# A change to a kernel

A Trainium2 kernel in raw Bass. Each change is traced through the code before it is run; then its result is given, and at the end why.

## The inputs

From the reference program:

~~~python
D_MODEL = 1024
BATCH = 1
SEQ = 256
DEPTH = 2
CHUNK = 64
N_BRANCH = 4
BR_WIDTH = D_MODEL // 4
POOL_WINDOWS = (2, 4, 8, 16)
POOL_GROUPS = len(POOL_WINDOWS)
POOL_GW = BR_WIDTH // POOL_GROUPS
DIFF_HEADS = 4
DIFF_QK_DIM = BR_WIDTH // (2 * DIFF_HEADS)
DIFF_V_DIM = 2 * DIFF_QK_DIM
ROPE_THETA = 10000.0
Q_BLOCK = 128
CONV_WIDTH = 31
SGU_LEN = 128
SGU_GROUPS = 4
SGU_GW = BR_WIDTH // SGU_GROUPS
D_FF = 2816
N_EXPERTS = 8
TOP_K = 2
D_FF_EXPERT = 3584
N_DENSE = (DEPTH + 1) // 2
N_MOE = DEPTH // 2
EPS = 1e-6
NEG_INF = -1e30
IN_A = BR_WIDTH
IN_Q = DIFF_HEADS * 2 * DIFF_QK_DIM
IN_K = DIFF_HEADS * 2 * DIFF_QK_DIM
IN_V = DIFF_HEADS * DIFF_V_DIM
IN_C = 2 * BR_WIDTH
IN_D = 2 * BR_WIDTH
D_IN = IN_A + IN_Q + IN_K + IN_V + IN_C + IN_D
kernel_name = "hybrid_gated_pool_diffattn_conv_sgu_moe"
~~~

The reference program's inputs, by name, type and shape:

~~~text
x: float32 [1, 256, 1024]
norm1_g: float32 [2, 1024]
w_in: float32 [2, 1024, 2048]
w_gate: float32 [2, 1024, 4096]
b_gate: float32 [2, 4096]
w_branch: float32 [2, 4, 256, 1024]
w_out: float32 [2, 1024, 1024]
pool_w: float32 [2, 4, 64, 64]
pool_scale: float32 [2, 256]
attn_qn_g: float32 [2, 32]
attn_kn_g: float32 [2, 32]
lam_q1: float32 [2, 32]
lam_k1: float32 [2, 32]
lam_q2: float32 [2, 32]
lam_k2: float32 [2, 32]
attn_subln_g: float32 [2, 64]
conv_w: float32 [2, 31, 256]
conv_b: float32 [2, 256]
conv_ln_g: float32 [2, 256]
conv_ln_b: float32 [2, 256]
sgu_ln_g: float32 [2, 256]
sgu_ln_b: float32 [2, 256]
sgu_w: float32 [2, 4, 128, 128]
sgu_b: float32 [2, 4, 128]
norm2_g: float32 [2, 1024]
ffn_w1: float32 [1, 1024, 2816]
ffn_w3: float32 [1, 1024, 2816]
ffn_w2: float32 [1, 2816, 1024]
moe_router: float32 [1, 1024, 8]
moe_w1: float32 [1, 8, 1024, 3584]
moe_w3: float32 [1, 8, 1024, 3584]
moe_w2: float32 [1, 8, 3584, 1024]
~~~

## The kernel

This version passes the check below. Parts that the changes do not touch are left out, as marked.

~~~python
import math
from contextlib import ExitStack
import numpy as np
import concourse.bass as bass
from concourse import mybir
F32 = mybir.dt.float32
F32R = mybir.dt.float32r
I32 = mybir.dt.int32
ALU = mybir.AluOpType
ACT = mybir.ActivationFunctionType
AX = mybir.AxisListType.X
P = 128
D = 1024
T = 256
TT = T // P
KT = D // P
L = 2
# ... lines 18 to 20 left out
QK = 32
# ... lines 22 to 29 left out
E = 8
US = 256
S_DENSE = FF // US
SLOTS = 3
# ... lines 34 to 36 left out
CAP = 128
MU = 512
S_MOE = FE // MU
STEPS = E * S_MOE
HALF = 1024
AHEAD = 6
SMALL = (1, 3, 5, 7)
HEAD = 2
LEAD = 2
FEW = 64
# ... lines 47 to 59 left out
PC_BG, PC_PS, PC_CB, PC_CG, PC_CBB, PC_CW = 0, 32, 34, 36, 38, 40
PC = PC_CW + 2 * TAPS
C_ID, C_TRI, C_COS, C_SIN, C_INV, C_IOTA = 0, 128, 256, 288, 320, 832
C_WANT = C_IOTA + 128
C_TOK = C_WANT + 8
# ... lines 65 to 169 left out
SEQ = step_order()
LAST = {p: SEQ.index((p, S_MOE - 1)) for p in range(E)}
def is_few(i):
    return SEQ[i][0] in SMALL
# ... lines 174 to 190 left out
def trunk_kernel(nc, x, norm1_g, w_in, w_gate, b_gate, w_branch, w_out, pool_w, pool_scale,
# ... lines 192 to 197 left out
    with ExitStack() as ctx:
        def sb(name, shape, dt=F32):
            return ctx.enter_context(nc.sbuf_tensor(name, shape, dt))
        def sem(name):
            return ctx.enter_context(nc.semaphore(name))
        bank = [ctx.enter_context(nc.psum_tensor(f"bank{b}", [P, 512], F32)) for b in range(8)]
        ring = sb("ring", [P, SLOTS, 2048])
        x_tok = sb("x_tok", [P, TT, D])
        shared8k = sb("shared8k", [P, 2048])
        xn = shared8k[:, :].rearrange("p (t d) -> p t d", t=TT)
        sc1 = shared8k[:, :].rearrange("p (m k) -> p m k", m=MAPS)
        merged = shared8k[:, :].rearrange("p (k t) -> p k t", k=KT)
        h_hi = sb("h_hi", [P, KT, T], F32R)
# ... lines 211 to 240 left out
        ident = const[:, C_ID:C_ID + P]
# ... lines 242 to 303 left out
        y_slot = [mix(D), ring[:, SLOTS - 1, 0:D]]
        y_low = ring[:, SLOTS - 1, D:2 * D]
        picks = mix(2, TT, CAP)
# ... lines 307 to 312 left out
        iota = const[:, C_IOTA:C_IOTA + CAP]
        want = const[:, C_WANT:C_WANT + E]
        token = const[:, C_TOK:C_TOK + TT]
        tie = const[:, C_TIE:C_TIE + E]
        ones = sb("ones", [P, P])
        fold = sb("fold", [P, FEW])
# ... lines 319 to 321 left out
        most = sb("most", [P, 1])
        most_i = sb("most_i", [P, 1], I32)
        perm_i = sb("perm_i", [P, E], I32)
        chosen_p = sb("chosen_p", [P, TT, E + 2])
# ... lines 326 to 333 stand in the diff
        order = scratch[0][:, 16:16 + E]
        last_small = scratch[0][:, 32:32 + E]
        perm = scratch[0][:, 48:48 + E]
        more = scratch[1][:, 0:E * E].rearrange("p (a b) -> p a b", a=E)
# ... lines 338 to 369 left out
        gathered = sem("gathered")
        hg_hi = sem("hg_hi")
        hg_ready = sem("hg_ready")
        ys_copied = sem("ys_copied")
        x_added = sem("x_added")
        x_stored = sem("x_stored")
        of_token_ready = sem("of_token_ready")
        of_slot_ready = sem("of_slot_ready")
        of_slot_copied = sem("of_slot_copied")
# ... lines 379 to 384 stand in the diff
        acc_unit_used = sem("acc_unit_used")
        x_loaded = [sem(f"x{t}_loaded") for t in range(TT)]
        ident_ones = sem("ident_ones")
        ident_set = sem("ident_set")
# ... lines 389 to 414 left out
        xn_ready = sem("xn_ready")
# ... lines 416 to 446 left out
        sent = sem("sent")
# ... lines 448 to 455 left out
        pick_ready = sem("pick_ready")
# ... lines 457 to 468 left out
        def signals(ins, sems, key):
            ins.then_inc(sems[plan.jobs[key][0]], 1)
# ... lines 471 to 483 left out
        def split_hi(m):
# ... lines 485 to 487 left out
            nc.scalar.activation(w_hi[:, m % HI, :], raw, ACT.Copy).then_inc(hi_ready[m % HI], 1)
# ... lines 489 to 496 left out
        def split_first_hi():
            nc.scalar.wait_ge(first_loaded, 16)
            nc.scalar.activation(w_hi[:, 0, EARLY], ring[:, 0, EARLY], ACT.Copy).then_inc(first_hi, 1)
        def split_rest_hi():
            raw = wait_raw(nc.scalar, 0)
            nc.scalar.activation(w_hi[:, 0, LATE], raw[:, LATE], ACT.Copy).then_inc(hi_ready[0], 1)
# ... lines 503 to 556 left out
        def expert_drams(key, expert):
            kind, i, j = key
            e, s = SEQ[i]
            at = bass.ds(expert(e), 1)
# ... lines 561 to 566 left out
        def _(sp):
            def wait_freed(n):
                if n in plan.split:
                    wait_lo(sp, plan.split[n])
                else:
                    wait_used(sp, n)
            for t in range(TT):
                sp.dma_start(x_tok[:, t, :], x[0, P * t:P * t + P, :]).then_inc(x_loaded[t], 16)
            units = len(plan.units)
            for n in range(units):
                if n >= SLOTS:
                    wait_freed(n - SLOTS)
                if n == 0:
                    sp.dma_start(ring[:, 0, EARLY], drams(plan.units[0][0])[:, EARLY]).then_inc(first_loaded, 16)
                    sp.dma_start(ring[:, 0, LATE], drams(plan.units[0][0])[:, LATE]).then_inc(loaded[0], 16)
                    continue
                sp.dma_start(ring[:, n % SLOTS, :], drams(plan.units[n][0])).then_inc(loaded[n % SLOTS], 16)
                if n == 2:
                    sp.dma_start(const[:, P:C_N], table[:, P:C_N]).then_inc(const_loaded, 16)
                    sp.dma_start(par_rows[PC_CW:PC, :, :], conv_w.rearrange("l t (h p) -> (t h) l p", p=P)).then_inc(rows_loaded, 16)
                    for c0, c, rows in ((PC_BG, 32, b_gate), (PC_PS, 2, pool_scale), (PC_CB, 2, conv_b), (PC_CG, 2, conv_ln_g),
                                        (PC_CBB, 2, conv_ln_b)):
                        sp.dma_start(par_rows[c0:c0 + c, :, :], rows.rearrange("l (k p) -> k l p", p=P)).then_inc(rows_loaded, 16)
            sp.wait_ge(merged_ready, 4 * L)
            sp.dma_start(g_row, norm2_g[L - 1, :].partition_broadcast(P)).then_inc(g_row_loaded, 16)
            values = {0: HEAD}
            def expert(e):
                if e not in values:
                    sp.wait_ge(perm_ready, 1)
                    values[e] = sp.value_load(perm_i[0:1, e:e + 1], min_val=0, max_val=E - 1)
                return values[e]
            for n, key in enumerate(ex.loads):
                j = n % RAW
                if n == RAW:
# ... lines 601 to 606 stand in the diff
                            sp.wait_ge(half_used, m + 1)
                        else:
                            wait_half_lo(sp, m)
                elif j >= MORE:
                    wait_freed(max(u for u in range(units) if u % SLOTS == j - MORE))
                sp.dma_start(raw_of(n), expert_drams(key, expert)).then_inc(raw_loaded[j], 16)
            sp.wait_ge(x_stored, 16 * TT)
        @block.gpsimd
        def _(pool):
            pool.memset(ident, 1.0).then_inc(ident_ones, 1)
            pool.wait_ge(ident_ones, 1)
            for sign in (1, -1):
                ins = pool.affine_select(out=ident, in_=ident, compare_op=ALU.is_ge, fill=0.0, base=0, pattern=[[-sign, P]],
                                         channel_multiplier=sign)
                if sign == 1:
                    ins.then_inc(ident_ones, 1)
                    pool.wait_ge(ident_ones, 2)
                else:
                    ins.then_inc(ident_set, 1)
# ... lines 626 to 631 left out
            for dst, src in ((qkg[:, :, 0, :], attn_qn_g), (qkg[:, :, 1, :], attn_kn_g),
# ... lines 633 to 635 left out
                pool.dma_start(dst, src.partition_broadcast(P)).then_inc(attn_loaded, 16)
            for l in range(L):
                pool.dma_start(ws[:, l, :, :], sgu_w[l].rearrange("g t s -> t g s")).then_inc(ws_loaded, 16)
            for dst, src in ((slg[:, :, :], sgu_ln_g), (slb[:, :, :], sgu_ln_b)):
                pool.dma_start(dst, src.partition_broadcast(P)).then_inc(bcast_loaded, 16)
# ... lines 641 to 645 left out
                h = 64 * (g % 2)
                pool.dma_start(pool_bd[h:h + 64, :, g // 2, h:h + 64], pool_w[:, g].rearrange("l c d -> c l d")).then_inc(bd_loaded, 16)
            pool.dma_start(router[:, :, :], moe_router[0].rearrange("(k p) e -> p k e", p=P)).then_inc(bcast_loaded, 16)
            pool.wait_ge(ws_loaded, 16 * L)
# ... lines 650 to 657 stand in the diff
                    pool.wait_ge(y_whole, e // 2 + 1)
# ... lines 659 to 665 stand in the diff
        def _(pe):
            def transposes(key, pairs):
                wait_free(pe, key)
                for o, i in pairs:
                    n = i.shape[0]
                    last = pe.transpose(o, i, ident[0:n, 0:n])
                signals(last, ready, key)
            def norm_transposes(l, which):
                for t in range(TT):
                    for j in range(4):
                        if j % 2 == 0:
                            pe.wait_ge(xn_ready, 2 * TT * (2 * l + (which == "n2")) + 2 * t + j // 2 + 1)
                        if t == 0:
                            wait_free(pe, (which, l, j))
                        for k in (2 * j, 2 * j + 1):
                            last = pe.transpose(bank_of((which, l, j))[:, T * (k % 2) + P * t:T * (k % 2) + P * t + P],
                                                xn[:, t, P * k:P * k + P], ident)
# ... lines 683 to 688 left out
            def feat_unit(key, ukey, k_guard=None):
                w, wl = parts(pe, ukey, "p (k c) -> p k c", KT)
                wait_free(pe, key)
                for c in range(2):
                    for k in range(KT):
                        if k_guard and c == 0 and k % 2 == 0:
                            wait_drained(pe, (*k_guard, k // 2))
                        cols = slice(P * c, P * c + P)
# ... lines 697 to 717 left out
            def acc_unit(ukey, ykey, lhs, first, final):
# ... lines 719 to 723 left out
                for t in range(TT):
                    for n in range(2):
                        b = 2 * t + n
                        cols = slice(512 * n, 512 * n + 512)
# ... lines 728 to 749 left out
            def scores(l, qb):
# ... lines 751 to 753 left out
                for c in range(CT):
                    for b in range(4):
                        rows = slice(QK * b, QK * b + QK)
# ... lines 757 to 835 left out
            def branch(l, n, i):
                pe.wait_ge(y_ready, 4 * l + n + 1)
                w, wl = parts(pe, ("branch", l, i), "p (k d) -> p k d", CT)
                for q in range(4):
                    key = ("br", l, i, q)
                    wait_free(pe, key)
                    for half in range(2):
                        cols = slice(P * (2 * q + half), P * (2 * q + half) + P)
# ... lines 844 to 931 left out
            def inner_few(kind, i, toks, b, gathers=None):
                for q in range(4):
                    if gathers is not None and q == 2:
                        pe.wait_ge(hg_ready, 2 * gathers + 2)
# ... lines 936 to 960 left out
            def inner(kind, i, tiles, rank, gathers=None):
                for q in range(4):
                    if gathers is not None and q == 2:
                        pe.wait_ge(hg_ready, 2 * gathers + 2)
                    outs = [(h_hi[:, 2 * q + k, toks], h_lo[:, 2 * q + k, toks], slice(MU * k, MU * k + MU), bank[b][:, :])
# ... lines 966 to 968 left out
            def outer(i, acts, rank, first, final, amid=None):
                for c in range(4):
                    if c == 2 and amid:
                        amid()
                    outs = [(hi, lo, slice(512 * n, 512 * n + 512), bank[b + n][:, :]) for hi, lo, b in acts(c) for n in range(2)]
                    m = ex.first[("w2", i, 0)] + c
                    half(m, rank(m), outs, lambda x: first and c == 0, lambda x: final and c == 3)
            def gather(e, c, b):
                pick = picks[:, e % 2, :, :]
                if c == 0:
                    pe.wait_ge(pick_ready, e + 1)
                for j in range(4):
                    k = 4 * c + j
                    for t in range(TT):
# ... lines 983 to 991 stand in the diff
                if i >= 1:
                    pe.wait_ge(act_done, i)
                for c in range(4):
                    hidden = sil[:, i % 2, P * c:P * c + P]
                    if is_few(i):
                        last = pe.matmul(bank[2][:, P * c:P * c + FEW], hidden, fold[:, :], start=True, stop=True)
                    else:
                        last = pe.transpose(bank[2][:, P * c:P * c + P], hidden, ident)
                last.then_inc(turned, 1)
            def last_outer():
                m0 = ex.first[("w2", STEPS - 1, 0)]
                for n in range(2):
                    for c in range(4):
# ... lines 1005 to 1009 left out
                        both = act_hi[:, (STEPS - 1) % 2, CAP * c:CAP * c + CAP]
# ... lines 1011 to 1013 left out
            def gathered_experts():
                for i in range(STEPS + 1):
                    coming = entering(i)
                    if i < STEPS:
                        e, s = SEQ[i]
                        tile = slice(CAP * (e % 2), CAP * (e % 2) + CAP)
                        if s == 0:
                            pe.wait_ge(hg_ready, 2 * e + 1)
# ... lines 1022 to 1026 left out
                            inner("h1", i, [(tile, 4)], ex.rank.get, e if s == 0 else None)
                    if 1 <= i < STEPS:
                        turn_hidden(i - 1)
                    if coming is not None:
# ... lines 1031 to 1038 stand in the diff
                        else:
# ... lines 1040 to 1054 stand in the diff
                        if s == 0 and d >= 2:
                            pe.wait_ge(ys_copied if is_few(i - 1) else y_whole, d // 2)
                        amid = (lambda: turn_hidden(STEPS - 1)) if i == STEPS - 1 else None
                        if i == STEPS:
# ... lines 1059 to 1061 left out
                        else:
                            outer(i - 1, lambda c: [(act_hi[:, (i - 1) % 2, CAP * c:CAP * c + CAP],
                                                     act_lo[:, (i - 1) % 2, CAP * c:CAP * c + CAP], 0)], ex.rank.get,
                                  s == 0, s == S_MOE - 1, amid)
            def all_tokens():
                tiles = [slice(P * t, P * t + P) for t in range(TT)]
                for i in range(STEPS + 1):
                    if i >= 1:
                        pe.wait_ge(prod_done, i)
# ... lines 1071 to 1076 stand in the diff
                        inner("h1", i, [(tiles[t], 4 + t) for t in range(TT)], int)
                        inner("h3", i, [(tiles[t], 6 + t) for t in range(TT)], int)
                    if i >= 1:
                        if i >= 2:
# ... lines 1081 to 1083 left out
            for c in range(2):
                gather(0, c, 5 + 2 * c)
# ... lines 1086 to 1089 left out
            with pe.If(most_tokens < CAP + 1):
# ... lines 1091 to 1094 left out
        def _(act_e):
            steps = [0]
            def step(ins):
                steps[0] += 1
                ins.then_inc(act_step, 1)
                act_e.wait_ge(act_step, steps[0])
            fn = act_e.activation
            done = [0]
# ... lines 1103 to 1108 left out
            for c0, src in ((0, norm1_g), (KT, norm2_g)):
                act_e.dma_start(gain_rows[c0:c0 + KT, :, :], src.rearrange("l (k p) -> k l p", p=P)).then_inc(gains_loaded, 16)
# ... lines 1111 to 1115 left out
            def norm(l, which):
# ... lines 1117 to 1124 left out
                for t in range(TT):
                    if n == 0:
                        act_e.wait_ge(x_loaded[t], 16)
                        step(fn(squares, x_tok[:, t, :], ACT.Square, accum_out=ssq[:, t, 0:1]))
                        fn(rms[:, t:t + 1], ssq[:, t, 0:1], ACT.Sqrt, scale=1.0 / D, bias=eps[:, :]).then_inc(rms_ready, 1)
# ... lines 1130 to 1136 left out
                    fn(rms[:, t:t + 1], ssq[:, t, 1:2], ACT.Sqrt, scale=1.0 / D, bias=rms0[:, t:t + 1]).then_inc(rms_ready, 1)
# ... lines 1138 to 1143 left out
                if n == 3:
                    act_e.wait_ge(bcast_loaded, 16 * BCASTS)
                    fn(router_hi[:, :, 0:E], router[:, :, :], ACT.Copy).then_inc(router_split_hi, 1)
# ... lines 1147 to 1155 left out
            def hooks(l, g):
# ... lines 1157 to 1161 left out
                if g == 1:
                    wait_ready(act_e, ("pool", l))
                    for c in range(CT):
                        last = fn(yT[0][:, c, :], bank_of(("pool", l))[:, T * c:T * c + T], ACT.Copy,
                                  scale=par[:, l, PC_PS + c:PC_PS + c + 1])
# ... lines 1167 to 1181 left out
                if g == 9:
# ... lines 1183 to 1185 left out
                    fn(orms[:, :], oss[:, :], ACT.Sqrt, scale=1.0 / VD, bias=eps[:, :]).then_inc(o_rooted, 1)
# ... lines 1187 to 1212 left out
            def y_hi(l, n):
# ... lines 1214 to 1224 left out
                fn(act_hi[:, n % 2, :], yT[i].rearrange("p c t -> p (c t)"), ACT.Copy).then_inc(y_hi_ready, 1)
            def m_hi(l, u):
# ... lines 1227 to 1231 left out
                fn(act_hi[:, (u + 1) % 2, :], merged_of(u), ACT.Copy).then_inc(m_hi_ready, 1)
            act_e.wait_ge(eps_set, 1)
            for l in range(L):
                norm(l, "n1")
                for w in IN_ORDER:
                    key = (w, l)
                    if w in ("q", "k"):
                        copy_out(key, qk_raw[:, :, int(w == "k"), :])
                        if w == "k":
# ... lines 1241 to 1245 left out
                            fn(qk_rms[:, :], qk_ss[:, :], ACT.Sqrt, scale=1.0 / QK, bias=eps[:, :]).then_inc(qk_rooted, 1)
# ... lines 1247 to 1273 left out
                fn(zrms[:, :], zss[:, :], ACT.Sqrt, scale=1.0 / BR, bias=eps[:, :]).then_inc(z_rooted, 1)
# ... lines 1275 to 1312 left out
            def gathered_hi(e, c, b):
                act_e.wait_ge(gathered, 2 * e + c + 1)
# ... lines 1315 to 1318 left out
                fn(h_hi[:, 4 * c:4 * c + 4, CAP * (e % 2):CAP * (e % 2) + n],
                   bank[b][:, :].rearrange("p (k n) -> p k n", k=4)[:, :, 0:n], ACT.Copy).then_inc(hg_hi, 1)
            def act_high(i):
                act_e.wait_ge(turned, i + 1)
                if is_few(i):
                    fn(act_hi[:, i % 2, :].rearrange("p (c n) -> p c n", c=4)[:, :, 0:FEW],
                       bank[2][:, :].rearrange("p (c n) -> p c n", c=4)[:, :, 0:FEW], ACT.Copy).then_inc(acth_done, 1)
                else:
                    fn(act_hi[:, i % 2, :], bank[2][:, :], ACT.Copy).then_inc(acth_done, 1)
            def gathered_experts():
                gathered_hi(0, 0, 5)
                gathered_hi(0, 1, 7)
                for u in range(ex.halves):
                    kind, i, j = ex.loads[u // 2]
                    done = (kind, j, u % 2)
                    if done == ("h1", 1, 1):
                        act_e.wait_ge(half_used, u + 1)
                        if is_few(i):
                            fn(act_lo[:, i % 2, :], bank[4][:, :], ACT.Copy).then_inc(z_copied, 1)
# ... lines 1338 to 1345 left out
                    if done == ("h3", 0, 1) and is_few(i):
# ... lines 1347 to 1349 left out
                        fn(sil[0:FEW, i % 2, :], bank[4][0:FEW, :], ACT.Silu)
                        fn(sil[FEW:P, i % 2, :], bank[4][0:FEW, :], ACT.Silu).then_inc(sil_done, 1)
                    if done == ("w2", 0, 1) and entering(i + 1) is not None:
                        gathered_hi(entering(i + 1), 1, 3)
                    if done == ("h3", 1, 1) and i == 0 and entering(0) is not None:
                        gathered_hi(entering(0), 1, 3)
                    if done == ("w2", 1, 1):
                        if i == STEPS - 2:
                            act_high(STEPS - 1)
                        if SEQ[i][1] == S_MOE - 1:
                            e = SEQ[i][0]
                            if e < E - 1:
                                act_e.wait_ge(half_used, u + 1)
# ... lines 1363 to 1380 stand in the diff
                                last.then_inc(y_whole, 1)
                    next_hi(u)
            def all_tokens():
                for u in range(ex.halves):
                    kind, i, j = ex.loads[u // 2]
                    done = (kind, j, u % 2)
                    if done == ("h1", 1, 1):
# ... lines 1388 to 1391 left out
                    turn = 0 if (i == 0 and done == ("h3", 1, 1)) else i + 1 if done == ("w2", 1, 1) else STEPS
                    if turn < STEPS:
                        act_e.wait_ge(turned, turn + 1)
                        for t in range(TT):
                            last = fn(act4_hi[:, :, P * t:P * t + P], bank[4 + t][:, :].rearrange("p (c n) -> p c n", c=4), ACT.Copy)
# ... lines 1397 to 1405 left out
        def _(dve):
            steps = [0]
            tt, ts, stt = dve.tensor_tensor, dve.tensor_scalar, dve.scalar_tensor_tensor
            def step(ins):
                steps[0] += 1
                ins.then_inc(dve_step, 1)
# ... lines 1412 to 1417 left out
            def at(key):
                return plan.split[plan.index[key]]
            FIRST = {0: ("in", 0, "q"), 1: ("h1", "dense", 0), 2: ("in", 1, "q")}
            def norm(l, which):
                n = 2 * l + (which == "n2")
                for t in range(TT):
# ... lines 1424 to 1427 left out
                    for h in range(2):
                        cols = slice(512 * h, 512 * h + 512)
                        if n == 3:
                            stt(out=xn[:, t, cols], in0=x_tok[:, t, cols], scalar=rstd[:, t:t + 1], in1=g_row[:, cols],
                                op0=ALU.mult, op1=ALU.mult).then_inc(xn_ready, 1)
                        else:
                            ts(xn[:, t, cols], x_tok[:, t, cols], rstd[:, t:t + 1], None, ALU.mult).then_inc(xn_ready, 1)
# ... lines 1435 to 1441 left out
                if n == 3:
                    dve.wait_ge(router_split_hi, 1)
                    tt(router_lo[:, :, 0:E], router[:, :, :], router_hi[:, :, 0:E].bitcast(F32), ALU.subtract).then_inc(router_split, 1)
                for j in range(4):
# ... lines 1446 to 1448 left out
                    for k in (2 * j, 2 * j + 1):
                        src = bank_of((which, l, j))[:, T * (k % 2):T * (k % 2) + T]
# ... lines 1451 to 1494 left out
            def pooling(l):
# ... lines 1496 to 1499 left out
                for g, (a, b, back) in enumerate(((w1s, w2s, 1), (w2s, w4s, 2), (w4s, w2s, 4), (w2s, w4s, 8))):
                    rows = slice(64 * (g % 2), 64 * (g % 2) + 64)
                    step(tt(b[:, :, now], a[:, :, now], a[:, :, PPAD - back:PPAD - back + T], ALU.add))
                    step(tt(pooled[rows, g // 2, :], b[rows, g // 2, now], invcnt[rows, g // 2, :], ALU.mult))
                tt(pooled[:, :, :], pooled[:, :, :], w1s[:, :, now], ALU.subtract).then_inc(pooled_ready, 1)
# ... lines 1505 to 1517 left out
            def z_norm_scale(l):
# ... lines 1519 to 1524 left out
                tt(zv[:, :, :], zv[:, :, :], slb[:, l, :].unsqueeze(1).to_broadcast([P, TT, BR]), ALU.add).then_inc(z_normed, 1)
# ... lines 1526 to 1534 left out
            def conv(l, n):
                if taps[0] != l:
                    taps[:] = [l, 0]
                for i in range(taps[1], min(taps[1] + n, TAPS * CT)):
                    k, c = divmod(i, CT)
                    col = PC_CW + 2 * k + c
                    if k == 0:
                        ins = ts(cy[:, c, :], u_pad[:, c, 0:T], par[:, l, col:col + 1],
                                 par[:, l, PC_CB + c:PC_CB + c + 1], ALU.mult, ALU.add)
                    else:
                        dve.wait_ge(dve_step, tap_done[c])
                        ins = stt(out=cy[:, c, :], in0=u_pad[:, c, k:k + T], scalar=par[:, l, col:col + 1],
                                  in1=cy[:, c, :], op0=ALU.mult, op1=ALU.add)
                    if i == TAPS * CT - 1:
                        ins.then_inc(conv_ready, 1)
                    else:
                        steps[0] += 1
                        tap_done[c] = steps[0]
                        ins.then_inc(dve_step, 1)
# ... lines 1554 to 1574 left out
            def conv_shift(l):
# ... lines 1576 to 1578 left out
                tt(cy[:, :, :], cy[:, :, :], mean, ALU.subtract).then_inc(c_shifted, 1)
                dve.wait_ge(c_shifted, l + 1)
                dve.sem_inc(drained[plan.jobs[("mean", l)][0]], 1)
            def conv_scale(l):
                wait_drained(dve, ("var", l))
                step(dve.reciprocal(crms[:, :], crms[:, :]))
                tt(cy[:, :, :], cy[:, :, :], crms[:, :].unsqueeze(1).to_broadcast([P, CT, T]), ALU.mult).then_inc(c_normed, 1)
            def y_lo(l, n):
                dve.wait_ge(y_hi_ready, 4 * l + n + 1)
                tt(act_lo[:, n % 2, :], yT[BR_ORDER[n]].rearrange("p c t -> p (c t)"), act_hi[:, n % 2, :].bitcast(F32),
                   ALU.subtract).then_inc(y_ready, 1)
            def m_lo(l, u):
                dve.wait_ge(m_hi_ready, 3 * l + u)
                tt(act_lo[:, (u + 1) % 2, :], merged_of(u), act_hi[:, (u + 1) % 2, :].bitcast(F32), ALU.subtract).then_inc(m_ready, 1)
# ... lines 1593 to 1595 left out
            def o_norm(l):
# ... lines 1597 to 1599 left out
                signals(tt(o_n[:, :, :], bank_of(("o", l))[:, :].rearrange("p (m d) -> p m d", m=MAPS),
                           orstd[:, :].unsqueeze(2).to_broadcast([P, MAPS, VD]), ALU.mult), drained, ("o", l))
# ... lines 1602 to 1604 left out
            def ffn(key, nsteps):
                for s in range(nsteps + 1):
                    for w in ("h1", "h3", "w2"):
# ... lines 1608 to 1622 left out
                        tt(act_lo[:, s % 2, :], g, act_hi[:, s % 2, :].bitcast(F32), ALU.subtract).then_inc(act_ready, 1)
            dve.memset(eps[:, :], EPS).then_inc(eps_set, 1)
            for l in range(L):
# ... lines 1626 to 1696 left out
                for n, i in enumerate(BR_ORDER):
# ... lines 1698 to 1700 left out
                    for q in range(4):
# ... lines 1702 to 1707 left out
                        else:
                            signals(tt(prod[:, q % 2, :], bank_of(key)[:, :], gt, ALU.mult), drained, key)
                            wait_drained(dve, key)
                            ins = tt(m, m, prod[:, q % 2, :], ALU.add)
                            if n == 3:
                                ins.then_inc(merged_ready, 1)
# ... lines 1714 to 1720 left out
                else:
                    dve.wait_ge(ident_set, 1)
                    tt(fold[:, :], ident[:, 0:FEW], ident[:, FEW:P], ALU.add).then_inc(fold_set, 1)
                    dve.memset(eye_r[:, FEW:P].bitcast(F32), 0.0)
                    dve.tensor_copy(eye_r[:, 0:FEW], ident[:, FEW:P]).then_inc(eye_set, 1)
# ... lines 1726 to 1758 left out
            tt(diff[:, :], top2[:, :], top1[:, :], ALU.subtract).then_inc(diff_ready, 1)
            def choose(e):
# ... lines 1761 to 1763 left out
                at = place[:, :, HEAD + 1:HEAD + 2] if e == 0 else place_p[:, :, e + 1:e + 2]
# ... lines 1765 to 1770 left out
                last.then_inc(pick_ready, 1)
# ... lines 1772 to 1795 left out
            ts(most_i[:, :], third[:, :], CAP / FEW, most[:, 0:1], ALU.mult, ALU.max).then_inc(most_ready, 1)
# ... lines 1797 to 1809 left out
            def arrange(n, src, dst):
                if n > 0:
                    dve.wait_ge(sent, 2 * n)
                hot = onehot.unsqueeze(1).to_broadcast([P, TT, E, E])
                tt(moved, hot, src[:, :, now].unsqueeze(2).to_broadcast([P, TT, E, E]), ALU.mult).then_inc(sent, 1)
                dve.wait_ge(sent, 2 * n + 1)
                dve.tensor_reduce(dst[:, :, now], moved, AX, ALU.add).then_inc(sent, 1)
# ... lines 1817 to 1824 left out
            dve.wait_ge(sent, 2)
# ... lines 1826 to 1831 left out
                if u + AHEAD < ex.halves:
                    split_half_lo(dve, u + AHEAD, u + AHEAD)
            def gathered_lo(e, c, b):
                dve.wait_ge(hg_hi, 2 * e + c + 1)
# ... lines 1836 to 1851 stand in the diff
            def lower(i):
                dve.wait_ge(acth_done, i + 1)
                if is_few(i):
                    both = act_hi[:, i % 2, :].rearrange("p (c n) -> p c n", c=4)
                    tt(both[:, :, FEW:CAP], bank[2][:, :].rearrange("p (c n) -> p c n", c=4)[:, :, 0:FEW],
                       both[:, :, 0:FEW].bitcast(F32), ALU.subtract).then_inc(act_done, 1)
                else:
                    tt(act_lo[:, i % 2, :], bank[2][:, :], act_hi[:, i % 2, :].bitcast(F32), ALU.subtract).then_inc(act_done, 1)
            def gathered_experts():
# ... lines 1861 to 1867 left out
                dve.memset(h_few[:, :, FEW:P], 0.0).then_inc(h_few_zero, 1)
                weights()
                arrange(1, gate, gate_p)
                dve.wait_ge(sent, 4)
                dve.tensor_copy(of_token[:, :, :, 0], gate_p[:, :, now]).then_inc(of_token_ready, 1)
                for u in range(ex.halves):
                    kind, i, j = ex.loads[u // 2]
                    done = (kind, j, u % 2)
                    now_at = i + (kind == "w2")
                    if done == ("h3", 0, 0) and i >= 1:
                        lower(i - 1)
                    if done == ("h3", 0, 1):
                        if i >= 2 and is_few(i - 2) and SEQ[i - 2][1] == S_MOE - 1:
                            join_y(SEQ[i - 2][0])
                        if entering(i) is not None:
                            gathered_lo(entering(i), 0, 3)
                    if done == ("h3", 1, 1):
                        dve.wait_ge(half_used, u + 1)
                        dve.wait_ge(sil_done, i + 1)
# ... lines 1887 to 1898 stand in the diff
                    next_lo(u)
                join_y(E - 1)
            def all_tokens():
                for m in range(2, AHEAD):
# ... lines 1903 to 1909 stand in the diff
                    if done == ("h3", 1, 1):
                        dve.wait_ge(half_used, u + 1)
                        dve.wait_ge(sil_done, i + 1)
                        for t in range(TT):
                            last = tt(sil[:, t, :], bank[6 + t][:, :], sil[:, t, :], ALU.mult)
                        last.then_inc(prod_done, 1)
                    if done == ("w2", 1, 1):
                        e = SEQ[i][0]
                        dve.wait_ge(half_used, u + 1)
                        for q in range(4):
                            t, n = divmod(q, 2)
                            xs = x_tok[:, t, 512 * n:512 * n + 512]
                            if i >= 1:
                                dve.wait_ge(x_added, 4 * (i - 1) + q + 1)
                                ins = stt(out=xs, in0=bank[q][:, :], scalar=gate_p[:, t, e + 1:e + 2], in1=xs, op0=ALU.mult, op1=ALU.add)
                            else:
                                dve.wait_ge(x_stored, 16 * TT)
                                ins = ts(xs, bank[q][:, :], gate_p[:, t, e + 1:e + 2], None, ALU.mult)
                            ins.then_inc(x_added, 1)
                    turn = 0 if (i == 0 and done == ("h3", 1, 1)) else i + 1 if done == ("w2", 1, 1) else STEPS
                    if turn < STEPS:
                        dve.wait_ge(acth_done, turn + 1)
                        for t in range(TT):
                            at = (slice(None), slice(None), slice(P * t, P * t + P))
                            last = tt(act4_lo[at], bank[4 + t][:, :].rearrange("p (c n) -> p c n", c=4), act4_hi[at].bitcast(F32), ALU.subtract)
                        last.then_inc(act_done, 1)
# ... lines 1936 to 1951 stand in the diff
            with dve.Else():
                all_tokens()
                add_all_tokens()
_INS = ['x', 'norm1_g', 'w_in', 'w_gate', 'b_gate', 'w_branch', 'w_out', 'pool_w', 'pool_scale', 'attn_qn_g', 'attn_kn_g',
        'lam_q1', 'lam_k1', 'lam_q2', 'lam_k2', 'attn_subln_g', 'conv_w', 'conv_b', 'conv_ln_g', 'conv_ln_b', 'sgu_ln_g',
        'sgu_ln_b', 'sgu_w', 'sgu_b', 'norm2_g', 'ffn_w1', 'ffn_w3', 'ffn_w2', 'moe_router', 'moe_w1', 'moe_w3', 'moe_w2']
TILES = {"w_in": (D, US), "w_gate": (D, US), "w_branch": (US, D), "w_out": (US, D), "ffn_w1": (D, US), "ffn_w3": (D, US),
         "ffn_w2": (US, D), "moe_w1": (D // 2, MU), "moe_w3": (D // 2, MU), "moe_w2": (2 * P, D)}
def in_tiles(a, rows, cols):
    lead, (r, c) = a.shape[:-2], a.shape[-2:]
    n = len(lead)
    a = a.reshape(*lead, r // rows, rows // P, P, c // cols, cols)
    a = a.transpose(*range(n), n, n + 3, n + 2, n + 1, n + 4)
    return a.reshape(*lead, r // rows, c // cols, P, rows // P * cols)
# ... lines 1966 to 1980 left out
~~~

## The check

Each version is built for the chip and then run in the instruction-level simulator with its race detector on. The run must end, and the outputs must be finite and agree with the reference within bounds. A version can fail by a data race, a semaphore race, a deadlock, NaN or inf, wrong values, a read of memory that it has not written, or a refusal by the build. The simulator fills memory that was never written with NaN and refuses most reads of bytes that still belong to an earlier tile.

## Change 1, to the kernel above

~~~diff
--- before.py
+++ after.py
@@ -326,8 +326,9 @@
         place_p = sb("place_p", [P, TT, E + 2])
         gate_p = sb("gate_p", [P, TT, E + 2])
         of_token = sb("of_token", [P, TT, E, 2])
-        slot_gate = sb("slot_gate", [P, 2])
-        slot_token = sb("slot_token", [P, 2], I32)
+        slot_gate = sb("slot_gate", [P, E])
+        slot_token = sb("slot_token", [P, E], I32)
+        xn_rows = nc.dram_tensor("xn_rows", (T, D), F32).ap()
         third = sb("third", [P, 1])
         scratch = [prod[:, 1, 128 * i:128 * i + 128] for i in range(4)]
         cnt = scratch[0][:, 0:E]
@@ -379,6 +380,8 @@
         y_whole = sem("y_whole")
         y_joined = sem("y_joined")
         scattered = sem("scattered")
+        xn_stored = sem("xn_stored")
+        rows_gathered = sem("rows_gathered")
         last_summed = sem("last_summed")
         ready = [sem(f"bank{b}_ready") for b in range(8)]
         drained = [sem(f"bank{b}_drained") for b in range(8)]
@@ -601,6 +604,9 @@
                     sp.wait_ge(x_part, 4 * (2 * L - 1))
                     for t in range(TT):
                         sp.dma_start(out[0, P * t:P * t + P, :], x_tok[:, t, :]).then_inc(x_stored, 16)
+                    sp.wait_ge(xn_ready, 2 * TT * 2 * L)
+                    for t in range(TT):
+                        sp.dma_start(xn_rows[P * t:P * t + P, :], xn[:, t, :]).then_inc(xn_stored, 16)
                 if n >= RAW:
                     for m in (2 * (n - RAW), 2 * (n - RAW) + 1):
                         if m in ex.whole:
@@ -650,8 +656,18 @@
             for l in range(L):
                 pool.affine_select(out=ws[:, l, :, :], in_=ws[:, l, :, :], compare_op=ALU.is_ge, fill=0.0, base=0,
                                    pattern=[[0, 4], [-1, P]], channel_multiplier=1).then_inc(ws_lower, 1)
+            def fetch_rows(e):
+                rows = FEW if e in SMALL else CAP
+                pool.wait_ge(of_slot_copied, e + 1)
+                pool.wait_ge(gathered, max(4, 2 * (e - 1)))
+                pool.indirect_dma_start(xn[0:rows, e % 2, :], None, xn_rows,
+                                        bass.IndirectOffsetOnAxis(ap=slot_token[0:rows, e:e + 1], axis=0)).then_inc(rows_gathered, 16)
             pool.wait_ge(x_stored, 16 * TT)
+            pool.wait_ge(xn_stored, 16 * TT)
             for e in range(E):
+                if e % 2 == 0 and e + 2 < E:
+                    fetch_rows(e + 2)
+                    fetch_rows(e + 3)
                 if e in SMALL:
                     pool.wait_ge(y_joined, e // 2 + 1)
                 else:
@@ -659,7 +675,7 @@
                 if e >= 1:
                     pool.wait_ge(scattered, 16 * e)
                 slots = slice(0, FEW if e in SMALL else CAP)
-                pool.indirect_dma_start(out[0], bass.IndirectOffsetOnAxis(ap=slot_token[slots, e % 2:e % 2 + 1], axis=0),
+                pool.indirect_dma_start(out[0], bass.IndirectOffsetOnAxis(ap=slot_token[slots, e:e + 1], axis=0),
                                         y_slot[e % 2][slots, :], None, compute_op=ALU.add).then_inc(scattered, 16)
             pool.wait_ge(scattered, 16 * E)
         @block.tensor
@@ -983,9 +999,23 @@
                         last = pe.matmul(bank[b][:, CAP * j:CAP * j + CAP], xn[:, t, P * k:P * k + P], pick[:, t, :],
                                          start=(t == 0), stop=(t == TT - 1))
                 last.then_inc(gathered, 1)
+            def turn_rows(e, c):
+                if c == 0:
+                    pe.wait_ge(rows_gathered, 16 * (e - 1))
+                for j in range(4):
+                    k = 4 * c + j
+                    last = pe.transpose(bank[3][:, CAP * j:CAP * j + CAP], xn[:, e % 2, P * k:P * k + P], ident)
+                last.then_inc(gathered, 1)
+            def bring(e, c):
+                if e < 2:
+                    gather(e, c, 3)
+                else:
+                    turn_rows(e, c)
             def tell_slots(e):
+                pe.wait_ge(pick_ready, e + 1)
+                at = slice(2, 4) if e == 1 else slice(0, 2)
                 for t in range(TT):
-                    last = pe.matmul(bank[3][:, 0:2], picks[:, e % 2, t, :], of_token[:, t, e, :], start=(t == 0), stop=(t == TT - 1))
+                    last = pe.matmul(bank[3][:, at], picks[:, e % 2, t, :], of_token[:, t, e, :], start=(t == 0), stop=(t == TT - 1))
                 last.then_inc(of_slot_ready, 1)
             def turn_hidden(i):
                 pe.wait_ge(prod_done, i + 1)
@@ -1031,8 +1061,8 @@
                         if coming % 2 == 1:
                             pe.wait_ge(hg_ready, 2 * coming)
                         else:
-                            pe.wait_ge(of_slot_copied, coming)
-                        gather(coming, 0, 3)
+                            pe.wait_ge(of_slot_copied, coming + 2)
+                        bring(coming, 0)
                     if i < STEPS:
                         if is_few(i):
                             inner_few("h3", i, tile, 6)
@@ -1040,15 +1070,17 @@
                             inner("h3", i, [(tile, 6)], ex.rank.get)
                         if coming is not None:
                             pe.wait_ge(hg_ready, 2 * coming + 1)
-                            gather(coming, 1, 3)
-                        if s == 3:
-                            if e % 2 == 1:
-                                pe.wait_ge(of_slot_copied, e)
-                            else:
-                                pe.wait_ge(hg_ready, 2 * (e + 1) + 2)
-                            if e == 0:
-                                pe.wait_ge(of_token_ready, 1)
-                            tell_slots(e)
+                            bring(coming, 1)
+                        if (e, s) == (0, 3):
+                            pe.wait_ge(hg_ready, 4)
+                            pe.wait_ge(of_token_ready, 1)
+                            tell_slots(0)
+                            tell_slots(1)
+                        if s == 4 and e + 2 < E:
+                            pe.wait_ge(of_slot_copied, e + 2)
+                            if e % 2 == 0:
+                                pe.wait_ge(hg_ready, 2 * (e + 2))
+                            tell_slots(e + 2)
                     if i >= 1:
                         pe.wait_ge(act_done, i)
                         d, s = SEQ[i - 1]
@@ -1071,6 +1103,8 @@
                         for t in range(TT):
                             for c in range(4):
                                 last = pe.transpose(bank[4 + t][:, P * c:P * c + P], sil[:, t, P * c:P * c + P], ident)
+                            if i == 1 and t == 0:
+                                last.then_inc(gathered, 2 * E - 2)
                         last.then_inc(turned, 1)
                         pe.wait_ge(act_done, i)
                     if i < STEPS:
@@ -1363,18 +1397,19 @@
                             act_e.wait_ge(of_slot_copied, e + 1)
                             if e >= 2:
                                 act_e.wait_ge(scattered, 16 * (e - 1))
+                            own = slice(e, e + 1)
                             for n in range(2):
                                 cols = slice(512 * n, 512 * n + 512)
                                 if e == E - 1:
                                     act_e.wait_ge(last_summed, n + 1)
                                 if e in SMALL:
                                     src = bank[5 + 2 * n]
-                                    fn(y_slot[1][0:FEW, cols], src[0:FEW, :], ACT.Copy, scale=slot_gate[0:FEW, 1:2])
-                                    last = fn(y_low[0:FEW, cols], src[FEW:P, :], ACT.Copy, scale=slot_gate[FEW:P, 1:2])
+                                    fn(y_slot[1][0:FEW, cols], src[0:FEW, :], ACT.Copy, scale=slot_gate[0:FEW, own])
+                                    last = fn(y_low[0:FEW, cols], src[FEW:P, :], ACT.Copy, scale=slot_gate[FEW:P, own])
                                     if e == E - 1 and n == 0:
                                         last.then_inc(ys_copied, 1)
                                 else:
-                                    last = fn(y_slot[0][:, cols], bank[n][:, :], ACT.Copy, scale=slot_gate[:, 0:1])
+                                    last = fn(y_slot[0][:, cols], bank[n][:, :], ACT.Copy, scale=slot_gate[:, own])
                             if e in SMALL:
                                 last.then_inc(ys_copied, 1)
                             else:
@@ -1836,16 +1871,15 @@
                 ks, t0 = slice(4 * c, 4 * c + 4), CAP * (e % 2)
                 src = bank[b][:, :].rearrange("p (k n) -> p k n", k=4)
                 if e in SMALL:
-                    ins = tt(h_hi[:, ks, t0 + FEW:t0 + CAP], src[:, :, FEW:CAP], h_hi[:, ks, t0:t0 + FEW].bitcast(F32), ALU.subtract)
+                    ins = tt(h_hi[:, ks, t0 + FEW:t0 + CAP], src[:, :, 0:FEW], h_hi[:, ks, t0:t0 + FEW].bitcast(F32), ALU.subtract)
                 else:
                     ins = tt(h_lo[:, ks, t0:t0 + CAP], src, h_hi[:, ks, t0:t0 + CAP].bitcast(F32), ALU.subtract)
                 ins.then_inc(hg_ready, 1)
             def copy_slots(e):
                 dve.wait_ge(of_slot_ready, e + 1)
-                if e >= 2:
-                    dve.wait_ge(scattered, 16 * (e - 1))
-                dve.tensor_copy(slot_gate[:, e % 2:e % 2 + 1], bank[3][:, 0:1])
-                dve.tensor_copy(slot_token[:, e % 2:e % 2 + 1], bank[3][:, 1:2]).then_inc(of_slot_copied, 1)
+                at = 2 if e == 1 else 0
+                dve.tensor_copy(slot_gate[:, e:e + 1], bank[3][:, at:at + 1])
+                dve.tensor_copy(slot_token[:, e:e + 1], bank[3][:, at + 1:at + 2]).then_inc(of_slot_copied, 1)
             def join_y(e):
                 dve.wait_ge(ys_copied, e // 2 + 1 + int(e == E - 1))
                 tt(y_slot[1][0:FEW, :], y_slot[1][0:FEW, :], y_low[0:FEW, :], ALU.add).then_inc(y_joined, 1)
@@ -1887,12 +1921,15 @@
                         tt(sil[:, i % 2, :], bank[6][:, :], sil[:, i % 2, :], ALU.mult).then_inc(prod_done, 1)
                         if i == 0 and entering(0) is not None:
                             gathered_lo(entering(0), 1, 3)
-                    if done == ("w2", 0, 1) and now_at < STEPS and SEQ[now_at][1] == 3:
-                        copy_slots(SEQ[now_at][0])
+                    if done == ("w2", 0, 1) and now_at < STEPS and SEQ[now_at] == (0, 3):
+                        copy_slots(0)
+                        copy_slots(1)
+                    if done == ("w2", 0, 1) and now_at < STEPS and SEQ[now_at][1] == 4 and SEQ[now_at][0] + 2 < E:
+                        copy_slots(SEQ[now_at][0] + 2)
                     if done == ("w2", 1, 1):
                         if entering(now_at) is not None:
                             gathered_lo(entering(now_at), 1, 3)
-                        if now_at < STEPS and SEQ[now_at][1] == 5 and SEQ[now_at][0] + 2 < E:
+                        if now_at < STEPS and SEQ[now_at][1] == 3 and SEQ[now_at][0] + 2 < E:
                             choose(SEQ[now_at][0] + 2)
                         if i == STEPS - 2:
                             lower(STEPS - 1)
@@ -1903,7 +1940,9 @@
                     split_half_lo(dve, m, m)
                 weights()
                 arrange(1, gate, gate_p)
-                dve.wait_ge(sent, 4)
+                dve.tensor_copy(slot_token[:, :], token[:, 0:1].to_broadcast([P, E])).then_inc(sent, 1)
+                dve.wait_ge(sent, 5)
+                dve.tensor_copy(slot_token[:, 2:3], token[:, 1:2]).then_inc(of_slot_copied, E)
                 for u in range(ex.halves):
                     kind, i, j = ex.loads[u // 2]
                     done = (kind, j, u % 2)
@@ -1936,16 +1975,14 @@
                     next_lo_all(u)
             def add_all_tokens():
                 dve.wait_ge(x_added, 4 * STEPS)
-                dve.memset(y_slot[1], 0.0)
-                dve.tensor_copy(slot_token[:, 1:2], token[:, 0:1]).then_inc(y_joined, E // 2)
+                dve.memset(y_slot[1], 0.0).then_inc(y_joined, E // 2)
                 for e, t in ((0, 0), (2, 1), (4, None)):
                     if e >= 2:
                         dve.wait_ge(scattered, 16 * (e - 1))
                     if t is None:
                         dve.memset(y_slot[0], 0.0).then_inc(y_whole, E // 2 - 2)
                     else:
-                        dve.tensor_copy(y_slot[0], x_tok[:, t, :])
-                        dve.tensor_copy(slot_token[:, 0:1], token[:, t:t + 1]).then_inc(y_whole, 1)
+                        dve.tensor_copy(y_slot[0], x_tok[:, t, :]).then_inc(y_whole, 1)
             most_tokens = dve.value_load(most_i[0:1, 0:1])
             with dve.If(most_tokens < CAP + 1):
                 gathered_experts()
~~~

### Trace

1. The diff, in order.
- `slot_gate`, `slot_token` grow from 2 columns to E=8. A DRAM tensor `xn_rows` (T, D) is added.
- New semaphores `xn_stored`, `rows_gathered`.
- SP stores both `xn[:, t, :]` to `xn_rows` after `xn_ready` 16.
- Pool: `fetch_rows(e)` gathers rows into `xn[0:rows, e % 2, :]`. Scatter indexes column e.
- PE: `turn_rows`, `bring`; `tell_slots` waits on `pick_ready` and uses bank 3 columns 2:4 for expert 1.
- PE: entering an even expert waits `of_slot_copied` >= coming+2. Tells move to (0,3) for experts 0 and 1, and to (e,4) for e+2.
- PE `all_tokens`: one transpose adds 14 to `gathered`.
- ACT: scale from column e.
- DVE: small lo part from `src[:, :, 0:FEW]`; `copy_slots` by column; copies and `choose` move.
- DVE `all_tokens`: `slot_token` filled early, `of_slot_copied` += 8.
- `add_all_tokens` no longer writes `slot_token`.

2. Does the store read finished `xn`? Each of four norms adds TT*2 = 4 to `xn_ready`, so 16 is the last half of the last norm, which writes `xn` with `g_row`. `xn_rows` row P*t+p is then token P*t+p. Pool waits `xn_stored` >= 32, the total of both stores, before any fetch. Reading the DRAM and overwriting `xn` are both ordered.

3. Can a fetch overwrite `xn` under a gather? Fetches 2 and 3 wait `gathered` >= 4, so both halves of experts 0 and 1 have been read. Fetch 4 waits 6, after `turn_rows(2, 1)`; fetch 5 waits 8; fetch 7 waits 12. Each is the last reader of that half of `xn`. Closed.

4. Is a small expert's upper half valid? Fetch 3 writes 64 rows; rows 64:128 keep earlier normalised values, written and finite. `turn_rows` transposes all 128, but `gathered_lo` now takes 0:FEW for small experts. The raw value and the hi value then have the same columns. An empty slot has gate 0, so its fetched row is scaled by zero.

5. Are picks overwritten early? `choose(2)` now runs at `("w2", 1, 1)` of (0,3). `copy_slots(0)` and `copy_slots(1)` precede it on DVE, waiting `of_slot_ready` 1 and 2. For e=2, `tell_slots(4)` at (2,4) follows `choose(4)` at (2,3) through `pick_ready` >= 5. The last choices are for experts 6 and 7. No early overwrite appears; the body of `choose` is partly left out.

6. Does the tell order deadlock? Entering 2 needs `of_slot_copied` >= 4, so (1,4) must precede it. `step_order` and `entering` are left out, so this cannot be settled from the printed lines. Expert 1's entry before (0,3) is consistent with the removed wait `hg_ready` 2*(e+1)+2. On Pool, scatter(0) stands behind fetch 3, which needs copy 4; ACT needs `scattered` >= 16 only at the end of expert 2. No printed cycle follows.

7. Bank 3 at (0,3): PE runs `tell_slots(0)` and `tell_slots(1)` back to back, columns 0:2 and 2:4. The second group's start clears bits, not the first group's finished data. `copy_slots(0)` waits only `of_slot_ready` >= 1, so may DVE read bank 3 while PE writes columns 2:4? The Trainium skill's PSUM page says two engines on one bank and quadrant collide even at different columns. DVE reaches the copy at `("w2", 0, 1)`, after `next_lo` for the previous w2 half; its waits are left out and may order it behind the outer matmuls, which follow both tells. Possible, not shown.

8. `rows_gathered`. Pool issues `fetch_rows(2)` then `fetch_rows(3)`, each `.then_inc(rows_gathered, 16)`. Between them stand `pool.wait_ge(of_slot_copied, 4)` and `pool.wait_ge(gathered, 4)`. Neither waits for fetch 2 to land. PE in `turn_rows(2, 0)` waits `rows_gathered` >= 16, having waited `of_slot_copied` >= 4. That same value releases fetch 3. So both DMAs can be counted while the PE wait is pending. Which increments can meet 16? Fetch 2's 16, or a mixture such as 12 from fetch 2 and 4 from fetch 3. Does the Pool queue order them? The Trainium skill's DMA page says each transfer posts increments from engines that finish independently, that two DMAs in flight on one semaphore can pass a wait before the first has landed, and that the same queue does not order them.

9. Does another line order the two? The scatter uses `pool.wait_ge(scattered, 16 * e)` before each new issue; fetch has no such line on `rows_gathered`. Pool's next wait is `y_whole` for scatter(0), after fetch 3. At e=2, fetch 4 waits `gathered` 6, which follows PE's wait at 16 and so cannot disturb it. Fetch 5 likewise waits `gathered` 8 but not fetch 4's completion, and `turn_rows(4, 0)` waits 48 while fetch 5 may already count. Fetch 7 against 6 repeats it with 80. `turn_rows(3, 0)` waits 32, the total of the issued pair, and is sound. The suspicion stands at experts 2, 4 and 6.

10. `all_tokens`: `gathered` becomes 2+14 = 16, covering fetch 7's 12; `of_slot_copied` 8 covers e=7. `slot_token` column 0 is tokens 0..127 and column 2 is 128..255, matching the scatters at e=0 and e=2. The `sent` wait at 5 covers arrange's 4 plus the fill. ACT scalars in the gathered path come from column e, copied before `of_slot_copied` e+1.

11. Weighing: the dataflow of rows, picks and columns holds. The unguarded shared count on `rows_gathered` is met on the normal path at expert 2 and needs no hidden line; the bank 3 overlap depends on hidden waits. Long spacing between fetches may hide wrong data, yet nothing orders the increments. The forecast is a semaphore race on `rows_gathered`.

Verdict before the run: it fails with a semaphore race (chance of passing: 27 in 100).

### Result

The version failed with a semaphore race.

~~~text
SemaphoreRace: PE (I-7805) waits for semaphore $138 rows_gathered >= 16, which can be met by Pool (I-1757) (incremented it to 16) and also by Pool (I-1762) (incremented it to 32): on hardware the wait may pass after either.
~~~

## Trying a fix

Steps 8 and 9 found this. PE (I-7805) is the wait for 16 in `turn_rows(2, 0)`; Pool (I-1757) and (I-1762) are fetches 2 and 3. Each fetch must wait for every earlier fetch's full count, which also mends the waits for 48 and 80.

~~~diff
--- before.py
+++ after.py
@@ -661,4 +661,6 @@
                 pool.wait_ge(of_slot_copied, e + 1)
                 pool.wait_ge(gathered, max(4, 2 * (e - 1)))
+                if e >= 3:
+                    pool.wait_ge(rows_gathered, 16 * (e - 2))
                 pool.indirect_dma_start(xn[0:rows, e % 2, :], None, xn_rows,
                                         bass.IndirectOffsetOnAxis(ap=slot_token[0:rows, e:e + 1], axis=0)).then_inc(rows_gathered, 16)
~~~

Fetch 3 is issued only after fetch 2 has posted all 16, so its increments follow those that PE's wait for 16 counts; fetches 5 and 7 likewise follow 48 and 80. The new wait depends only on DMAs already issued, so it adds no cycle. The main risk is a fault hidden until now: the bank 3 overlap of step 7, or the left-out order of step 6. Chance of passing: 77 in 100.

The patched version passed the check.

The run confirms that the added Pool wait removes the race; it was not run on a chip. The patch cures the fault and keeps the fetches, but gives up the overlap within each pair. "Each fetch must wait" is too strong: fetches 4 and 6 are already behind the earlier fetches through `hg_ready` and `of_slot_copied`. The bank 3 doubt of step 7 was not tested alone, but the patched version passed with those lines unchanged.

## Why change 1 failed

The deciding rule is that, where a wait counts a DMA's increments, an increment which that wait did not count is safe only when it is ordered after that wait, or after the increments which the wait counted. The patch supplies the second order.

Before the change, `gather` read `xn` directly and no row fetch existed. The scatters, which do share one semaphore, each waited for `16 * e` first.

In the failing version a chip could transpose stale `xn` rows; no chip run is shown.

The trace in hindsight. Step 8 decided it, by finding that neither Pool wait between the two fetches covers the first one's landing; step 9 extended it correctly to 48 and 80. The wait for 32 does hold already in the failing version: fetch 4 needs `of_slot_copied` >= 5, and `tell_slots(4)` comes only after PE waits for `hg_ready` >= 8, that is, after expert 3 is turned.

Steps 5, 6 and 7 rested partly on left-out lines. The order doubt of step 6 and the bank 3 doubt of step 7 concern lines that stand unchanged in the patched version, and its run reported neither a deadlock nor a conflict on bank 3 on the path it ran.

To carry over. When a change counts two DMAs on one semaphore, whether they stand on one queue or on two, check whether anything orders the second issue after the first has landed, or after the wait for the first. If nothing does, a threshold below the pair's total does not show which transfer has landed.
